# A change to a kernel

A Trainium2 kernel in raw Bass. Each change is traced through the code before it is run; then its result is given, and at the end why.

## The inputs

From the reference program:

~~~python
D_MODEL = 1024
BATCH = 1
SEQ = 256
DEPTH = 2
POOL_WINDOWS = (2, 4, 8, 16)
N_POOL_GROUPS = 4
POOL_GROUP_DIM = 64
POOL_WIDTH = N_POOL_GROUPS * POOL_GROUP_DIM
DIFF_HEADS = 6
DIFF_HEAD_DIM = 64
DIFF_V_DIM = 2 * DIFF_HEAD_DIM
DIFF_QK = 2 * DIFF_HEADS * DIFF_HEAD_DIM
DIFF_WIDTH = DIFF_HEADS * DIFF_V_DIM
DIFF_QBLOCK = 128
CONV_CH = 256
CONV_WIDTH = 31
MOBA_HEADS = 6
MOBA_HEAD_DIM = 128
MOBA_WIDTH = MOBA_HEADS * MOBA_HEAD_DIM
MOBA_BLOCK = 256
MOBA_TOPK = 3
MOBA_QCHUNK = 16
MIX_WIDTH = POOL_WIDTH + DIFF_WIDTH
AB_IN = POOL_WIDTH + 2 * DIFF_QK + DIFF_WIDTH
CD_IN = 2 * CONV_CH + 3 * MOBA_WIDTH
D_FF = -(-8 * D_MODEL // (3 * 256)) * 256
N_AB = (DEPTH + 1) // 2
N_CD = DEPTH // 2
EPS = 1e-6
NEG = -1e30
kernel_name = "hybrid_pool_diffattn_conformer_moba_trunk"
_drawn_inputs = setup_inputs
def setup_inputs(seed: int = 0) -> dict:
    key = jax.random.key(seed)
    ks = jax.random.split(key, 20)
    f32 = jnp.float32
    def nrm(k, shape, s):
        return jax.random.normal(k, shape, f32) * s
    return {
        "x": nrm(ks[0], (BATCH, SEQ, D_MODEL), 1.0),
        "norm_mix_g": 1.0 + nrm(ks[1], (DEPTH, D_MODEL), 0.02),
        "norm_ffn_g": 1.0 + nrm(ks[2], (DEPTH, D_MODEL), 0.02),
        "norm_final_g": 1.0 + nrm(ks[3], (D_MODEL,), 0.02),
        "ab_w_in": nrm(ks[4], (N_AB, D_MODEL, AB_IN), D_MODEL ** -0.5),
        "ab_w_out": nrm(ks[5], (N_AB, MIX_WIDTH, D_MODEL), MIX_WIDTH ** -0.5),
        "pool_w": nrm(ks[6], (N_AB, N_POOL_GROUPS, POOL_GROUP_DIM, POOL_GROUP_DIM), POOL_GROUP_DIM ** -0.5),
        "pool_scale": 1.0 + nrm(ks[7], (N_AB, POOL_WIDTH), 0.02),
        "diff_lambda": nrm(ks[8], (N_AB, 4, DIFF_HEAD_DIM), 0.1),
        "diff_subln_g": 1.0 + nrm(ks[9], (N_AB, DIFF_V_DIM), 0.02),
        "cd_w_in": nrm(ks[10], (N_CD, D_MODEL, CD_IN), D_MODEL ** -0.5),
        "cd_w_out": nrm(ks[11], (N_CD, MIX_WIDTH, D_MODEL), MIX_WIDTH ** -0.5),
        "conv_w": nrm(ks[12], (N_CD, CONV_WIDTH, CONV_CH), CONV_WIDTH ** -0.5),
        "conv_b": nrm(ks[13], (N_CD, CONV_CH), 0.02),
        "conv_ln_g": 1.0 + nrm(ks[14], (N_CD, CONV_CH), 0.02),
        "conv_ln_b": nrm(ks[15], (N_CD, CONV_CH), 0.02),
        "ffn_w_gate": nrm(ks[16], (DEPTH, D_MODEL, D_FF), D_MODEL ** -0.5),
        "ffn_w_up": nrm(ks[17], (DEPTH, D_MODEL, D_FF), D_MODEL ** -0.5),
        "ffn_w_down": nrm(ks[18], (DEPTH, D_FF, D_MODEL), D_FF ** -0.5),
    }
def setup_inputs(seed=0):
    import zlib
    import numpy as np
    out = dict(_drawn_inputs(seed))
    spreads = {}
    factors = {'norm_ffn_g': 3.253,
     'norm_final_g': 3.013,
     'pool_scale': 7.182,
     'diff_subln_g': 3.933,
     'conv_b': 5.781,
     'conv_ln_g': 8.0,
     'conv_ln_b': 8.0}
    for name, (base, spread) in spreads.items():
        noise = np.random.default_rng([zlib.crc32(name.encode()), seed]).standard_normal(out[name].shape)
        drawn = base * np.exp(spread * noise) if base else spread * noise
        out[name] = __import__('jax').numpy.asarray(drawn.astype(out[name].dtype))
    for name, factor in factors.items():
        out[name] = (out[name] * factor).astype(out[name].dtype)
    return out
~~~

## The kernel

This version passes the check below. Parts that the changes do not touch are left out, as marked.

~~~python
import math
from contextlib import ExitStack
import concourse.bass as bass
from concourse import mybir
F32 = mybir.dt.float32
F32R = mybir.dt.float32r
BF16 = mybir.dt.bfloat16
ALU = mybir.AluOpType
ACT = mybir.ActivationFunctionType
AX_X = mybir.AxisListType.X
P = 128
HALVES = 2
# ... lines 13 to 18 left out
CONSTS_MADE = MASK_MADE + 1 + sum(1 + (w - 1) for w in POOL_WINDOWS)
CONV_SWISHED = 5
SLAB = 2048
PARTED = 4
FIRST_SLABS = 2
FIRST_PARTS = 3
RAW_SLOTS = 3
# ... lines 26 to 29 left out
NCH = 11
SEVEN_AT = ((4, 8), (4, 8))
SPARE = RAW_SLOTS
EARLY = SPARE + 1
def before(l, i):
    return i - 2 if i - 2 in SEVEN_AT[l] else i - 1
def half_of_acts(l, i):
# ... lines 37 to 89 stand in the diff
                for n in range(2):
                    slab(("up", l, i, n))
# ... lines 92 to 97 stand in the diff
QK_PAIR_BANKS = (4, 5)
Q_FIRST = (0, 3)
R_BANK = 2
SCORE_BANKS = ((0, 1, 2), (0, 1, 2), (6, 4, 5))
PROB_T_BANKS = ((6, 7), (6, 2), (6, 4))
# ... lines 103 to 105 left out
def trunk(nc, x, x_cols, norm_mix_g, norm_ffn_g, norm_final_g, params_in, slabs, out):
    SEQ, D = x.shape
    KC = D // P
# ... lines 109 to 115 left out
    HALFD = D // 2
    assert SEQ == 2 * P and D == 1024 and DFF == NCH * 256 and POOL == 256 and CONV == 256
    loads, preps, place = places()
# ... lines 119 to 125 left out
    def up_slab(l, i):
        return place["up", l, i, 0]
    def down_slab(l, i):
        return place["down", l, i]
    def seven_no(l, i):
        return len(SEVEN_AT[0]) * l + SEVEN_AT[l].index(i)
    def ends_mixed(l, a):
        return l == 0 and a == NCH - 3
# ... lines 134 to 136 left out
    with ctx:
        def sb(name, shape, dt=F32):
            return ctx.enter_context(nc.sbuf_tensor(name, shape, dt))
        def sem(name):
            return ctx.enter_context(nc.semaphore(name))
        raw = sb("raw", [P, RAW_SLOTS, SLAB])
# ... lines 143 to 154 left out
        ident = sb("ident", [P, P])
# ... lines 156 to 171 left out
        with ExitStack() as mixing:
            def mix_sb(name, shape):
                return mixing.enter_context(nc.sbuf_tensor(name, shape, F32))
# ... lines 175 to 183 left out
        spare = sb("spare", [P, SLAB])
        forms = spare[:, :].rearrange("p (h k t) -> p h k t", h=HALVES, k=KC)
        bank = ctx.enter_context(nc.psum_tensor("bank", [P, 8, 512], F32))
# ... lines 187 to 206 left out
        tmp_a = work[:, 4:8, :].rearrange("p (n b) k -> p n (b k)", b=2)
        xT_hi, xT_lo = (xT[:, :, s, :, :].rearrange("p k n t -> p n k t") for s in range(2))
        act_sb = work[:, 0:4, :].rearrange("p (n b) k -> p n (b k)", b=2)
        gate_up = work[:, 4:12, :].rearrange("p (n m b) k -> p n m (b k)", n=2, m=2)
        actT_hi = yT_hi[:, :, 0:6, :]
# ... lines 212 to 218 stand in the diff
        u_even = branch[:, 2:4, 0:UPAD + SEQ]
        u_odd = xn[:, 0:2 * (UPAD + SEQ)].rearrange("p (b t) -> p b t", b=2)
        dT = u_sb
        ones = probT[:, 0, 0, :]
        qT, kT = qk_sb[:, 0, :, :], qk_sb[:, 1, :, :]
# ... lines 224 to 241 left out
        raw_loaded = [sem(f"raw_loaded{i}") for i in range(EARLY + 1)]
        block_sum = sem("block_sum")
# ... lines 244 to 248 left out
        seven_copied = sem("seven_copied")
        seven_added = sem("seven_added")
        half_loaded = [sem(f"half_loaded{i}") for i in range(PARTED - FIRST_SLABS)]
# ... lines 252 to 256 left out
        slab_used = sem("slab_used")
# ... lines 258 to 305 left out
        up_done = sem("up_done")
        silu_done = sem("silu_done")
        act_ready = sem("act_ready")
        act_t = sem("act_t")
        summed = sem("summed")
        at_hi = sem("at_hi")
        at_lo = sem("at_lo")
# ... lines 313 to 316 left out
        def pow_no(kind, a, b=0):
            return POWS.index((kind, a, b)) + 1
        def slot(s):
            return s % SLOTS
        def raw_of(r, c=slice(0, SLAB)):
# ... lines 322 to 331 stand in the diff
        def up_no(l, i):
            return (len(EDGE) + 2) * l + EDGE.index(i) + 1
        def last_up_no(q):
            return len(EDGE) + q + 1
        def turn_no(l, n):
# ... lines 337 to 344 stand in the diff
                + 2 * (i - len(EDGE) - 2 * sum(a < i for a in SEVEN_AT[l])) + q + 1
        def part_no(s, p=0):
            return FIRST_SLABS * p + s + 1 if s < FIRST_SLABS else FIRST_SLABS * (FIRST_PARTS - 1) + s + 1
        block = ctx.enter_context(nc.Block())
        @block.sync
        def _(sp):
            def load(n):
                key, r, free = loads[n]
                for what, count in free or ():
                    sp.wait_ge({"lo": lo_ready, "forms": forms_ready, "sum": block_sum}[what], count)
                for b in range(2):
                    c = slice(b * SLAB // 2, (b + 1) * SLAB // 2)
                    sp.dma_start(raw_of(r, c), piece(n, c.start, c.stop)).then_inc(raw_loaded[r], 16)
            def load_first():
                for p in range(FIRST_PARTS):
                    if p == 0:
                        sp.dma_start(raw[:, 0, 0:256], piece(0, 0, 256)).then_inc(first_half_loaded, 16)
                    for s in range(FIRST_SLABS):
# ... lines 363 to 366 left out
                        sp.dma_start(raw[:, s, c], piece(s, c.start, c.stop)).then_inc(first_loaded[FIRST_PARTS * s + p], 16)
# ... lines 368 to 371 left out
                for s in range(FIRST_SLABS):
                    for c0 in range(FIRST_PARTS * 512, SLAB, 256):
                        sp.dma_start(raw[:, s, c0:c0 + 256], piece(s, c0, c0 + 256)).then_inc(raw_loaded[s], 16)
                sp.dma_start(rest_of(4, KC), cols_of(4, KC)).then_inc(cols_loaded[3], 16)
            def load_seconds():
                for b in range(2):
                    c = slice(b * SLAB // 2, (b + 1) * SLAB // 2)
                    for n in range(FIRST_SLABS, PARTED):
                        key, r, free = loads[n]
# ... lines 381 to 420 left out
        def _(pool):
            made = [0]
            def step(ins):
                made[0] += 1
                ins.then_inc(consts, 1)
                pool.wait_ge(consts, made[0])
# ... lines 427 to 453 left out
        def _(act):
            A = nc.scalar.activation
            def split_hi(s):
                r, made = preps[s]
                act.wait_ge(raw_loaded[r], made)
                if s >= SLOTS:
                    act.wait_ge(slab_used, s - SLOTS + 1)
                c = slice((FIRST_PARTS * 512 if s < FIRST_SLABS else SLAB // 2) if s < PARTED else 0, SLAB)
                A(w_hi[:, s % SLOTS, c], raw_of(r, c), ACT.Copy).then_inc(hi_ready, 1)
            def split_sum_hi(l, i, name):
                s = place[name, l, i]
                act.wait_ge(block_sum, 4 * seven_no(l, i) + SUMS.index(name) + 1)
                act.wait_ge(slab_used, s - SLOTS + 1)
                A(w_hi[:, s % SLOTS, :], raw_of(preps[s][0]), ACT.Copy).then_inc(hi_ready, 1)
# ... lines 468 to 603 left out
            def mix1_act():
# ... lines 605 to 664 left out
                A(yT_hi[:, :, 0:2, :].rearrange("p h c t -> p c h t"),
                  conv_acc.rearrange("p c (h t) -> p c h t", h=2), ACT.Copy, scale=0.5).then_inc(branch_act, 1)
# ... lines 667 to 680 left out
            def last_scale(half):
# ... lines 682 to 684 left out
                A(h[:, half, c], gained[:, 1 - half, :], ACT.Copy, scale=rstd[:, half:half + 1]).then_inc(last_scaled, 1)
            def ffn_act(l):
                U = 2 * NCH * l
                def silu(i, half, p):
                    if half == 0:
                        act.wait_ge(up_done, up_no(l, i))
                    else:
                        act.wait_ge(slab_used, up_slab(l, i) + 2)
                    A(tmp_t[:, p, :], bank[:, 4 + p, 0:256], ACT.Silu).then_inc(silu_done, 1)
                def at_hi_evac(n, p, ip, half):
                    act.wait_ge(act_t, turn_no(l, n))
                    A(actT_hi[:, half, 2 * ip:2 * ip + 2, :].rearrange("p k t -> p (k t)"),
                      bank[:, 6 + p, 0:256], ACT.Copy).then_inc(at_hi, 1)
# ... lines 698 to 702 left out
                for b in range(2):
                    act.wait_ge(xt_lo, norm_no(2 * l + 1, 0, b) + 1)
                    A(forms[:, 0, 4 * b:4 * b + 4, :], bank[:, 6 + b, :].rearrange("p (k t) -> p k t", k=4),
                      ACT.Copy).then_inc(x_kept, 1)
# ... lines 707 to 718 left out
                def pair_low(i, q):
                    if l == 0 and i == NCH - 1:
                        act.wait_ge(up_done, last_up_no(q))
                    else:
                        act.wait_ge(slab_used, up_slab(l, i) + q + 1)
                    act.wait_ge(act_ready, U + 2 * i + q - 1)
                    b = 4 + 2 * q
                    A(gate_up[:, q, :, :], bank[:, b:b + 2, SEQ:2 * SEQ], ACT.Copy).then_inc(low_copied, 1)
                def gate_silu(n, q):
                    act.wait_ge(summed, sum_no(l, n))
                    A(act_sb[:, q, :], gate_up[:, q, 0, :], ACT.Silu).then_inc(silu_done, 1)
                def act_hi(n, q, ip):
                    act.wait_ge(act_ready, U + n + 1)
                    A(actT_hi[:, :, 2 * ip + q, :], act_sb[:, q, :].rearrange("p (h t) -> p h t", h=HALVES),
                      ACT.Copy).then_inc(at_hi, 1)
                def chunk(i, p):
# ... lines 735 to 738 left out
                    split_hi(s + 1)
# ... lines 740 to 743 left out
                    split_hi(s + 2)
                    gate_silu(2 * i + 1, 1)
                    act_hi(2 * i + 1, 1, p)
                def second_before_seven(i, p):
                    a = i + 2
                    pair_low(i, 0)
                    split_hi(up_slab(l, i + 1) + 1)
                    gate_silu(2 * i, 0)
                    split_hi(place["down", l, i])
                    act_hi(2 * i, 0, p)
                    if i == 2:
                        forms_split()
                    pair_low(i, 1)
# ... lines 757 to 798 stand in the diff
                    seven_hi(a, 1)
                    seven_silu(a, 2)
                    if ends_mixed(l, a):
                        split_hi(up_slab(l, a + 2) + 1)
                        seven_silu(a, 3)
                    else:
                        seven_silu(a, 3)
                        split_hi(up_slab(l, a + 2) + 1)
                    seven_hi(a, 2)
                    seven_hi(a, 3)
                    split_hi(place["down", l, a])
                for i in range(2, NCH - 1):
                    if i + 1 in SEVEN_AT[l]:
                        chunk_before_seven(i, half_of_acts(l, i))
                    elif i + 2 in SEVEN_AT[l]:
                        if i == 2 or in_seven(l, i - 1):
                            split_hi(up_slab(l, i + 1))
                        second_before_seven(i, half_of_acts(l, i))
# ... lines 817 to 853 left out
            A(w_hi[:, 0, 0:256], raw[:, 0, 0:256], ACT.Copy).then_inc(first_half_hi, 1)
# ... lines 855 to 872 left out
        def _(dve):
# ... lines 874 to 879 left out
            def split_lo(s):
                dve.wait_ge(hi_ready, s + 1)
                c = slice((FIRST_PARTS * 512 if s < FIRST_SLABS else SLAB // 2) if s < PARTED else 0, SLAB)
                V.tensor_tensor(w_lo[:, s % SLOTS, c], raw_of(preps[s][0], c),
                                w_hi[:, s % SLOTS, c].bitcast(F32), ALU.subtract).then_inc(lo_ready, 1)
# ... lines 885 to 900 left out
            def cols_los(*ks):
                for k in ks:
                    if k == 0:
                        dve.wait_ge(cols_loaded[0], 16)
                        for half in range(HALVES):
                            V.tensor_scalar(xT_hi[:, half, 0, :], x_in[0][:, half * P:(half + 1) * P], gcol[:, 0:1],
                                            None, ALU.mult).then_inc(col0_hi, 1)
# ... lines 908 to 983 left out
            def norm_lo(st, half, blocks=(0, 1)):
                for b in blocks:
                    dve.wait_ge(xt_hi, norm_no(st, half, b) + 1)
                    hi, lo = (t[:, half, 4 * b:4 * b + 4, :] for t in (xT_hi, xT_lo))
# ... lines 988 to 1030 left out
            def reciprocals(j):
                dve.wait_ge(exp_done, 2 * (3 + j) + 2)
                both = lambda t: t[:, :].rearrange("p (q m) -> p q m", q=2)[:, :, 0:2]
# ... lines 1034 to 1071 left out
            def prepare():
                dve.wait_ge(params_loaded, 16)
                prod = lam_in[:, :, :].rearrange("p (a b) n -> p a b n", b=2)
                link(V.tensor_tensor(prod[:, :, 0, :], prod[:, :, 0, :], prod[:, :, 1, :], ALU.mult))
                V.reduce_sum(lam_t[:, 0:2], prod[:, :, 0, :], AX_X).then_inc(lam_exp, 1)
                link(V.memset(coef[:, :], 1.0))
                link(V.tensor_scalar(subg[:, :], subg[:, :], 1.0 - LAM_INIT, None, ALU.mult))
                link(V.tensor_scalar(chan_half[:, :, :], chan[:, :, TAPS + 1:TAPS + 3], 0.5, None, ALU.mult))
# ... lines 1080 to 1160 left out
            def mix1_dve():
# ... lines 1162 to 1218 left out
                V.tensor_scalar(meansq[:, 2:4], mv[:, :, 1], EPS, None, ALU.add).then_inc(pow_asked, 1)
# ... lines 1220 to 1236 left out
                V.scalar_tensor_tensor(conv_acc[:, :, :], conv_in[:, :, 0:SEQ], 1.0, conv_acc[:, :, :],
                                       ALU.add, ALU.mult).then_inc(branch_dve, 1)
# ... lines 1239 to 1246 left out
            def ffn_dve(l):
                U = 2 * NCH * l
                def activate(n, p):
                    dve.wait_ge(silu_done, U + n + 1)
                    V.tensor_tensor(tmp_a[:, p, :], bank[:, 4 + p, 256:512], tmp_t[:, p, :], ALU.mult)\
                        .then_inc(act_ready, 1)
                def at_lo_evac(n, np_, ip, half):
                    dve.wait_ge(at_hi, U + n + 1)
                    hi = actT_hi[:, half, 2 * ip:2 * ip + 2, :].rearrange("p k t -> p (k t)")
                    lo = actT_lo[:, half, 2 * ip:2 * ip + 2, :].rearrange("p k t -> p (k t)")
                    V.tensor_tensor(lo, bank[:, 6 + np_, 0:256], hi.bitcast(F32), ALU.subtract).then_inc(at_lo, 1)
                def make_forms():
                    n = KC // 2
                    a11, a12, a21, a22 = (forms[:, h, k:k + n, :] for h in (1, 0) for k in (0, n))
# ... lines 1261 to 1266 left out
                    V.tensor_tensor(a12, a12, a11, ALU.subtract).then_inc(forms_made, 1)
# ... lines 1268 to 1300 left out
                def pair_sum(i, q):
                    b = 4 + 2 * q
                    if l == 1 and i == NCH - 1:
                        dve.wait_ge(slab_used, up_slab(l, i) + q + 1)
                        V.reduce_sum(gate_up[:, q, :, :], bank[:, b:b + 2, :].rearrange("p m (s t) -> p m t s", s=2),
                                     AX_X).then_inc(summed, 1)
                    else:
                        dve.wait_ge(low_copied, 2 * (len(LOW_AT[0]) if l else 0) + 2 * LOW_AT[l].index(i) + q + 1)
                        V.tensor_tensor(gate_up[:, q, :, :], bank[:, b:b + 2, 0:SEQ], gate_up[:, q, :, :],
                                        ALU.add).then_inc(summed, 1)
                def swiglu(n, q):
                    dve.wait_ge(silu_done, U + n + 1)
                    V.tensor_tensor(act_sb[:, q, :], act_sb[:, q, :], gate_up[:, q, 1, :], ALU.mult)\
                        .then_inc(act_ready, 1)
                def act_lo(n, q, ip):
                    dve.wait_ge(at_hi, U + n + 1)
                    V.tensor_tensor(actT_lo[:, :, 2 * ip + q, :], act_sb[:, q, :].rearrange("p (h t) -> p h t", h=HALVES),
                                    actT_hi[:, :, 2 * ip + q, :].bitcast(F32), ALU.subtract).then_inc(at_lo, 1)
                def chunk(i, p):
                    s = up_slab(l, i) + 3
                    pair_sum(i, 0)
                    split_lo(s)
                    swiglu(2 * i, 0)
                    split_lo(s + 1)
# ... lines 1325 to 1328 left out
                    split_lo(s + 2)
                    swiglu(2 * i + 1, 1)
                    act_lo(2 * i + 1, 1, p)
                def split_forms():
                    dve.wait_ge(forms_hi_ready, l + 1)
                    V.tensor_tensor(forms_lo[:, :, :, :], forms[:, :, :, :], forms_hi[:, :, :, :].bitcast(F32),
# ... lines 1335 to 1345 stand in the diff
                def second_before_seven(i, p):
                    a = i + 2
                    pair_sum(i, 0)
                    split_lo(up_slab(l, i + 1) + 1)
                    swiglu(2 * i, 0)
                    split_lo(down_slab(l, i))
                    act_lo(2 * i, 0, p)
                    if i == 2:
                        split_forms()
                    pair_sum(i, 1)
                    seven_lo(a, "b11")
# ... lines 1357 to 1429 stand in the diff
                        chunk_before_seven(i, half_of_acts(l, i))
                    elif i + 2 in SEVEN_AT[l]:
                        if i == 2 or in_seven(l, i - 1):
                            split_lo(up_slab(l, i + 1))
                        second_before_seven(i, half_of_acts(l, i))
                    elif i in SEVEN_AT[l]:
                        seven(i)
                    elif not in_seven(l, i):
                        chunk(i, half_of_acts(l, i))
                        if i + 3 in SEVEN_AT[l]:
                            split_lo(up_slab(l, i + 2))
                last = NCH - 1
                nxt, st = place["end", l], 2 * l + 2
                if l == 0:
                    if ends_mixed(l, before(l, last)):
                        split_lo(down_slab(l, before(l, last)))
# ... lines 1446 to 1487 left out
            ffn_dve(1)
        @block.tensor
        def _(pe):
            T = nc.tensor
# ... lines 1492 to 1501 stand in the diff
                     midway=None):
                per = KC // slabs
                for k in range(KC):
                    if k == KC // 2 and midway:
                        midway()
# ... lines 1507 to 1510 left out
                    hi, lo = w_part(static + k // per, (k % per) * width, width)
                    last = split_product(bank[:, b, 0:width], xT_hi[:, half, k, :], xT_lo[:, half, k, :],
                                         hi, lo, k == 0, k == KC - 1)
                    if release and k % per == per - 1:
                        last.then_inc(slab_used, 1)
                if not release:
                    last.then_inc(done, 1)
            def first_units():
# ... lines 1519 to 1525 left out
                for k in range(KC):
                    for u in range(2):
                        t, b0 = u + 2 * (k // 4), 4 + 2 * u
                        w1, w2 = w_part(t, (k % 4) * 512, 512)
# ... lines 1530 to 1553 left out
                        if k % 4 == 3:
                            last.then_inc(slab_used, 1)
# ... lines 1556 to 1570 left out
            def qk_tile(j, sub, b, c, ks=range(KC), release=False):
                s = NAT[0] + 2 * j
                for k in ks:
                    if k % 4 == 0:
                        pe.wait_ge(lo_ready, s + k // 4 + 1)
                    hi, lo = w_part(s + k // 4, (k % 4) * 512 + sub * P, P)
                    last = split_product(bank[:, b, c:c + 256], hi, lo, xT_hi[:, :, k, :], xT_lo[:, :, k, :],
                                         k == 0, k == KC - 1)
                    if release and k % 4 == 3:
                        last.then_inc(slab_used, 1)
                return last
            def qk_pair_tile(j, sub):
# ... lines 1583 to 1589 left out
                for k in range(KC):
                    hi, _ = w_part(s + k // 4, (k % 4) * 512 + sub * P, P)
                    T.matmul(bank[:, b, :], hi, xT[:, k, :, :, :], start=k == 0, stop=False)
                for k in range(KC):
                    _, lo = w_part(s + k // 4, (k % 4) * 512 + sub * P, P)
                    last = T.matmul(bank[:, b, 0:SEQ], lo, xT_hi[:, :, k, :], start=False, stop=k == KC - 1)
                    if sub == 3 and k % 4 == 3:
                        last.then_inc(slab_used, 1)
                if sub < 3:
                    last.then_inc(tile_done, 1)
            def first_qk_chunk():
                (q0, kb), q1 = QK_BANKS[0], Q_FIRST[1]
                first, second = range(KC // 2), range(KC // 2, KC)
# ... lines 1603 to 1701 left out
            def rows_product(s, static, half, b, act_hi, act_lo, first, last_slab, slabs=1, release=None):
                pe.wait_ge(lo_ready, s + 1)
                for k in range(2):
                    hi, lo = w_part(static, k * D + b * HALFD, HALFD)
# ... lines 1706 to 1837 left out
            def ffn(l):
                U, f, e = 2 * NCH * l, ffn0[l], NCH - 1
                def up(i, half, n, static, st=None, midway=None):
                    if n >= 2:
                        pe.wait_ge(act_ready, U + n - 1)
                    unit(up_slab(l, i), static, half, 4 + i,
                         release=half == 1, done=up_done, st=st, midway=midway)
                def transposes(n, p):
                    pe.wait_ge(act_ready, U + n + 1)
                    if n >= 2:
                        pe.wait_ge(at_lo, U + n - 1)
# ... lines 1849 to 1852 left out
                def down(i, n, static, half, ip, first=False, final=False, between=None, blocks=(0, 1), slabs=1, release=None):
                    pe.wait_ge(at_lo, U + n + 1)
                    for b in blocks:
                        rows_product(down_slab(l, i), static, half, b, actT_hi[:, half, 2 * ip:2 * ip + 2, :],
                                     actT_lo[:, half, 2 * ip:2 * ip + 2, :], first, final, slabs, release)
                        if b == 0 and between:
                            between()
# ... lines 1860 to 1874 left out
                def pair(s, static, b, done=None, between=None):
                    pe.wait_ge(lo_ready, s + 1)
                    for m in range(2):
                        if m and between:
                            between()
                        for k in range(KC):
                            hi, _ = w_part(static, 2 * k * P + m * P, P)
                            T.matmul(bank[:, b + m, :], hi, xT[:, k, :, :, :], start=k == 0, stop=False)
                        for k in range(KC):
                            _, lo = w_part(static, 2 * k * P + m * P, P)
                            last = T.matmul(bank[:, b + m, 0:SEQ], lo, xT_hi[:, :, k, :], start=False, stop=k == KC - 1)
                    last.then_inc(done or slab_used, 1)
                def chunk(i, halves=(0, 1)):
                    s, d = up_slab(l, i), before(l, i)
# ... lines 1889 to 1891 left out
                    else:
                        pe.wait_ge(act_ready, U + 2 * i - 1)
                    pair(s, s, 4)
                    if paired:
                        pe.wait_ge(summed, sum_no(l, 2 * i - 1))
                    else:
                        pe.wait_ge(at_lo, U + 2 * i)
# ... lines 1899 to 1915 stand in the diff
                    (s2, s4), (s3, s1) = (tuple((forms_hi[:, h, k:k + n, :], forms_lo[:, h, k:k + n, :]) for k in (0, n))
# ... lines 1917 to 1953 stand in the diff
                    elif not in_seven(l, i):
                        chunk(i, (0,) if l == 0 and i == e - 1 else (0, 1))
                def final_by_tiles(half):
                    a_hi, a_lo = (t[:, half, 2 * LAST_ACT[l]:2 * LAST_ACT[l] + 2, :] for t in (actT_hi, actT_lo))
                    pe.wait_ge(lo_ready, down_slab(l, e) + 1)
                    for k in range(2):
                        pe.wait_ge(at_lo, U + 2 * e + 1 + k)
                        for b in range(2):
                            hi, lo = w_part(down_slab(l, e), k * D + b * HALFD, HALFD)
                            last = split_product(bank[:, 2 * half + b, :], a_hi[:, k, :], a_lo[:, k, :], hi, lo,
# ... lines 1964 to 1966 left out
                d, used = before(l, e), up_done if l == 0 else slab_used
                if not ends_mixed(l, d):
                    pe.wait_ge(act_ready, U + 2 * e - 1)
                    pair(up_slab(l, e), up_slab(l, e), 4, used)
                pe.wait_ge(at_lo, U + 2 * e)
                pair(up_slab(l, e) + 1, up_slab(l, e) + 1, 6, used)
                down(d, 2 * e - 1, down_slab(l, d), 0, half_of_acts(l, d))
                final_by_tiles(0)
                if l == 0:
# ... lines 1976 to 1979 left out
                    down(e, 2 * e + 1, down_slab(l, e), 1, LAST_ACT[l], final=True,
                         between=lambda: norm_transposes(st + 1, 0, (1,)))
                else:
# ... lines 1983 to 1986 left out
                    for c in (0, 256):
                        for k in range(2):
                            hi, lo = w_part(down_slab(l, e), k * D + HALFD + c, 256)
                            o = bank[:, 4, 0:256] if c else bank[:, 3, 0:256]
                            last = split_product(o, a_hi[:, k, :], a_lo[:, k, :], hi, lo, c > 0 and k == 0, k == 1)
                        last.then_inc(slab_used if c else edge_done, 1)
# ... lines 1993 to 1998 left out
def kernel(**inputs):
# ... lines 2000 to 2024 left out
    for l in range(2):
# ... lines 2026 to 2036 left out
        gate, up, down = (a[k][l] for k in ("ffn_w_gate", "ffn_w_up", "ffn_w_down"))
        def block(i, j):
            return columns(4 * j, 4, (gate, 256 * i, 256), (up, 256 * i, 256))
        for key, _, _ in places()[0]:
# ... lines 2041 to 2054 left out
    for name in _INS:
        t = _np.ascontiguousarray(a[name])
        arrays[f"in_{name}"] = t
        args.append(nc.dram_tensor(f"in_{name}", t.shape, _mybir.dt.from_np(t.dtype), kind="ExternalInput").ap())
    args.append(nc.dram_tensor("out", a["x"].shape, _mybir.dt.float32, kind="ExternalOutput").ap())
# ... lines 2060 to 2062 left out
~~~

## The check

Each version is built for the chip and then run in the instruction-level simulator with its race detector on. The run must end, and the outputs must be finite and agree with the reference within bounds. A version can fail by a data race, a semaphore race, a deadlock, NaN or inf, wrong values, a read of memory that it has not written, or a refusal by the build. The simulator fills memory that was never written with NaN and refuses most reads of bytes that still belong to an earlier tile.

## Change 1, to the kernel above

~~~diff
--- before.py
+++ after.py
@@ -37,53 +37,61 @@
     return (i + sum(i - 2 >= a for a in SEVEN_AT[l])) % 2
 def places():
     loads, preps, place = [], [], {}
-    ring, counts = list(range(RAW_SLOTS)) + [EARLY], [0] * (EARLY + 1)
-    free = [None] * (EARLY + 1)
+    counts = [0] * (EARLY + 1)
+    freed = {r: (0, []) for r in range(RAW_SLOTS)}
+    freed[EARLY] = (0, [])
     units = 0
-    def load(key, r):
+    def load(key):
         n = len(loads)
+        r = min(freed, key=lambda q: freed[q][0])
+        _, waits = freed.pop(r)
         counts[r] += 16 if FIRST_SLABS <= n < PARTED else 16 * LOADS
-        loads.append((key, r, free[r]))
+        loads.append((key, r, waits))
         return r, counts[r]
     def prepare(key, r, made):
         place[key] = len(preps)
         preps.append((r, made))
-        free[r] = [("lo", len(preps))]
+    def free(r, *more):
+        freed[r] = (len(preps), [("lo", len(preps))] + list(more))
     def slab(key):
-        r = ring.pop(0)
-        ring.append(r)
-        prepare(key, *load(key, r))
+        r, made = load(key)
+        prepare(key, r, made)
+        if r != EARLY:
+            free(r)
     for l in range(2):
         place["mix", l] = len(preps)
         for n in range(NAT[l] + 6):
             slab(("mix", l, n))
-            if len(loads) == PARTED:
-                ring.remove(EARLY)
         place["out", l] = len(preps)
         for n in range(4):
             slab(("out", l, n))
+        spare = (len(preps) + 1, [("lo", place["down", 0, NCH - 2] + 1)] if l else [])
         for i in range(NCH):
             if i in SEVEN_AT[l]:
-                x, y, z = ring
                 if i == SEVEN_AT[l][0]:
-                    free[SPARE] = (free[SPARE] or []) + [("forms", l + 1)]
-                b11 = load(("block", l, i, 0), x)
-                b12 = load(("block", l, i + 1, 0), y)
-                b22 = load(("block", l, i + 1, 1), z)
-                down = load(("down", l, i - 1), SPARE)
-                prepare(("b11", l, i), *b11)
+                    freed[SPARE] = (spare[0] + 99, spare[1] + [("forms", l + 1)])
+                x, x_made = load(("block", l, i, 0))
+                y, y_made = load(("block", l, i + 1, 0))
+                z, z_made = load(("block", l, i + 1, 1))
+                d, d_made = load(("down", l, before(l, i)))
+                prepare(("b11", l, i), x, x_made)
+                prepare(("t3", l, i), y, None)
+                prepare(("t2", l, i), y, None)
+                prepare(("down", l, before(l, i)), d, d_made)
+                free(d)
+                e, e_made = load(("block", l, i, 1))
+                place["raw", l, i] = ((x, x_made), (y, y_made), (z, z_made), (e, e_made))
                 prepare(("t1", l, i), x, None)
-                prepare(("t3", l, i), y, None)
-                prepare(("t2", l, i), x, None)
-                b21 = load(("block", l, i, 1), y)
-                place["raw", l, i] = (b11, b12, b22, b21)
-                prepare(("down", l, i - 1), *down)
-                prepare(("b22", l, i), *b22)
-                prepare(("b21", l, i), *b21)
-                free[y].append(("sum", 4 * units + 4))
-                prepare(("t4", l, i), x, None)
-                prepare(("down", l, i + 1), *load(("down", l, i + 1), SPARE))
-                ring[:] = [z, y, x]
+                free(x)
+                d, d_made = load(("down", l, i + 1))
+                prepare(("b21", l, i), e, e_made)
+                prepare(("b22", l, i), z, z_made)
+                free(z)
+                free(e, ("sum", 4 * units + 4))
+                prepare(("t4", l, i), y, None)
+                free(y)
+                prepare(("down", l, i + 1), d, d_made)
+                free(d)
                 units += 1
                 continue
             if i - 1 not in SEVEN_AT[l]:
@@ -92,6 +100,7 @@
                 if i:
                     slab(("down", l, before(l, i)))
         slab(("down", l, NCH - 1))
+        freed.pop(SPARE, None)
         place["end", l] = len(preps)
     return loads, preps, place
 QK_BANKS = ((0, 1), (4, 5), (4, 5))
@@ -212,7 +221,8 @@
         actT_lo = yT_lo[:, :, 0:6, :]
         sum_a, sum_b, sum_c, sum_d = (
             [work[:, 4 * j:4 * j + 4, :].rearrange("p b k -> p (b k)") for j in (1, 2, 0)] + [xn[:, 0:HALFD]])
-        seven_out = (sum_c, sum_b, sum_a, sum_d)
+        SEVEN_COPIED = (("b11", sum_a), ("t2", sum_d), ("t1", sum_b))
+        seven_out = (sum_b, sum_a, sum_c[:, 0:256], sum_d)
         seven_tmp = [xn[:, HALFD + 256 * j:HALFD + 256 * j + 256] for j in range(2)]
         UPAD = 16
         u_in = branch[:, 0:2, 0:UPAD + SEQ]
@@ -322,10 +332,9 @@
             return spare[:, c] if r == SPARE else early[:, c] if r == EARLY else raw[:, r, c]
         def norm_no(st, half=0, b=0):
             return 4 * (st - 1) + 2 * half + b
-        SUMS = ("t1", "t3", "t2", "t4")
+        SUMS = ("t3", "t2", "t1", "t4")
         LOW_AT = [[i for i in range(2, NCH - l) if not in_seven(l, i)] for l in range(2)]
-        SEVEN_HALF, SEVEN_CHUNK, SEVEN_TURN_BANK = (0, 1, 1, 0), (1, 1, 0, 0), (7, 4, 7, 6)
-        LAST_TURN_BANK = (7, 4, 6, 7)
+        SEVEN_HALF, SEVEN_CHUNK = (0, 1, 1, 0), (1, 0, 1, 0)
         EDGE = (0, 1)
         LAST_ACT = (2, half_of_acts(1, NCH - 1))
         TURNED = [2 * j + half for j in EDGE for half in range(HALVES)]
@@ -337,8 +346,8 @@
             return len(TURNED) * l + 4 * (len(SEVEN_AT[0]) if l else 0) + TURNED.index(n) + 1
         def seven_turn_no(l, i, j):
             return len(TURNED) * (l + 1) + 4 * seven_no(l, i) + j + 1
-        def turn_bank(l, a, j):
-            return (LAST_TURN_BANK if ends_mixed(l, a) else SEVEN_TURN_BANK)[j]
+        def turned(j):
+            return bank[:, 7, 256 * (j % 2):256 * (j % 2) + 256]
         def sum_no(l, n):
             i, q = divmod(n, 2)
             return (2 * (NCH - len(EDGE)) - 4 * len(SEVEN_AT[0])) * l \
@@ -757,42 +766,50 @@
                     split_hi(place["b11", l, a])
                     gate_silu(2 * i + 1, 1)
                     act_hi(2 * i + 1, 1, p)
-                    split_sum_hi(l, a, "t1")
+                    split_sum_hi(l, a, "t3")
                 def chunk_before_seven(i, p):
                     a = i + 1
                     pair_low(i, 0)
                     gate_silu(2 * i, 0)
-                    split_sum_hi(l, a, "t3")
+                    split_sum_hi(l, a, "t2")
                     act_hi(2 * i, 0, p)
                     pair_low(i, 1)
-                    split_sum_hi(l, a, "t2")
+                    split_hi(place["down", l, i])
                     gate_silu(2 * i + 1, 1)
                     act_hi(2 * i + 1, 1, p)
                 def forms_split():
                     act.wait_ge(forms_made, l + 1)
                     A(forms_hi[:, :, :, :], forms[:, :, :, :], ACT.Copy).then_inc(forms_hi_ready, 1)
-                def seven_copy(a):
-                    act.wait_ge(slab_used, place["b11", l, a] + 1)
-                    act.wait_ge(act_ready, U + 2 * a - 1)
-                    A(sum_a, bank[:, 4, :], ACT.Copy).then_inc(seven_copied, 1)
+                def seven_copy(a, m):
+                    name, o = SEVEN_COPIED[m]
+                    act.wait_ge(slab_used, place[name, l, a] + 1)
+                    if m != 1:
+                        act.wait_ge(act_ready, U + 2 * a - 1 + (m == 2))
+                    A(o, bank[:, 4, :], ACT.Copy).then_inc(seven_copied, 1)
                 def seven_silu(a, j):
-                    act.wait_ge(seven_added, 7 * seven_no(l, a) + (4, 5, 6, 7)[j])
+                    if j == 2:
+                        act.wait_ge(slab_used, place["b22", l, a] + 1)
+                    else:
+                        act.wait_ge(seven_added, 3 * seven_no(l, a) + (1, 2, 0, 3)[j])
                     if j >= 2:
                         act.wait_ge(act_ready, U + 2 * a + j - 1)
-                    A(seven_tmp[j % 2], seven_out[j][:, 0:256], ACT.Silu).then_inc(silu_done, 1)
+                    A(seven_tmp[j % 2], (bank[:, 4, :] if j == 2 else seven_out[j])[:, 0:256], ACT.Silu)\
+                        .then_inc(silu_done, 1)
                 def seven_hi(a, j):
                     act.wait_ge(act_t, seven_turn_no(l, a, j))
                     half, ip = SEVEN_HALF[j], half_of_acts(l, a + SEVEN_CHUNK[j])
-                    A(actT_hi[:, half, 2 * ip:2 * ip + 2, :].rearrange("p k t -> p (k t)"),
-                      bank[:, turn_bank(l, a, j), 0:256], ACT.Copy).then_inc(at_hi, 1)
+                    A(actT_hi[:, half, 2 * ip:2 * ip + 2, :].rearrange("p k t -> p (k t)"), turned(j),
+                      ACT.Copy).then_inc(at_hi, 1)
                 def seven(a):
-                    split_hi(place["down", l, a - 1])
-                    seven_copy(a)
+                    seven_copy(a, 0)
+                    split_sum_hi(l, a, "t1")
+                    split_hi(place["b21", l, a])
+                    seven_copy(a, 1)
                     split_hi(place["b22", l, a])
-                    split_hi(place["b21", l, a])
                     split_sum_hi(l, a, "t4")
+                    seven_copy(a, 2)
+                    split_hi(place["down", l, a + 1])
                     seven_silu(a, 0)
-                    split_hi(place["down", l, a + 1])
                     seven_silu(a, 1)
                     split_hi(up_slab(l, a + 2))
                     seven_hi(a, 0)
@@ -1335,11 +1352,13 @@
                                     ALU.subtract).then_inc(forms_ready, 1)
                 def block_add(a, m):
                     raws = place["raw", l, a]
-                    for r, made in ((raws[0], raws[1]), (raws[2],), (), (raws[3],))[m]:
+                    for r, made in ((raws[1], raws[2]), (raws[0],), (), (raws[3],))[m]:
                         dve.wait_ge(raw_loaded[r], made)
+                    if m == 2:
+                        dve.wait_ge(block_sum, 4 * seven_no(l, a) + 2)
                     x, y, z, e = (raw_of(r) for r, _ in raws)
-                    o, p, q = ((x, y, x), (y, z, y), (x, z, x), (x, e, x))[m]
-                    V.tensor_tensor(o, p, q, ALU.subtract).then_inc(block_sum, 1)
+                    o, p, q = ((y, z, y), (y, y, x), (x, z, y), (y, e, y))[m]
+                    V.tensor_tensor(o, p, q, ALU.add if m == 1 else ALU.subtract).then_inc(block_sum, 1)
                 def seven_lo(a, *names):
                     for name in names:
                         split_lo(place[name, l, a])
@@ -1357,73 +1376,60 @@
                     swiglu(2 * i + 1, 1)
                     block_add(a, 0)
                     act_lo(2 * i + 1, 1, p)
-                    block_add(a, 1)
                 def chunk_before_seven(i, p):
                     a = i + 1
+                    seven_lo(a, "t3")
                     pair_sum(i, 0)
-                    seven_lo(a, "t1")
+                    block_add(a, 1)
                     swiglu(2 * i, 0)
                     block_add(a, 2)
                     act_lo(2 * i, 0, p)
-                    seven_lo(a, "t3")
+                    seven_lo(a, "t2")
                     pair_sum(i, 1)
-                    seven_lo(a, "t2")
+                    split_lo(down_slab(l, i))
                     swiglu(2 * i + 1, 1)
                     act_lo(2 * i + 1, 1, p)
                 def seven_add(a, m):
-                    name, b, o, i = (("t2", 6, sum_d, sum_a), ("t1", 5, sum_b, sum_d), ("t3", 7, sum_d, sum_d),
-                                     ("t1", 5, sum_c, sum_d), ("b22", 4, sum_b, sum_b), ("b21", 5, sum_a, sum_a),
-                                     ("t4", 6, sum_d, sum_d))[m]
+                    dve.wait_ge(slab_used, place[("t1", "b21", "t4")[m], l, a] + 1)
                     if m == 0:
-                        dve.wait_ge(seven_copied, seven_no(l, a) + 1)
-                    if m in (1, 3):
-                        dve.wait_ge(seven_added, 7 * seven_no(l, a) + m)
-                    dve.wait_ge(slab_used, place[name, l, a] + 1)
-                    V.tensor_tensor(o, bank[:, b, :], i, ALU.add).then_inc(seven_added, 1)
+                        dve.wait_ge(seven_copied, 3 * seven_no(l, a) + 3)
+                    o, b = ((sum_b, 6), (sum_a, 5), (sum_d, 6))[m]
+                    V.tensor_tensor(o, bank[:, b, :], o, ALU.add).then_inc(seven_added, 1)
                 def seven_gate(a, j):
                     n = U + 2 * a + j + 1
-                    both = seven_out[j]
+                    both = bank[:, 4, :] if j == 2 else seven_out[j]
                     dve.wait_ge(silu_done, n)
-                    V.tensor_tensor(both[:, 0:256], seven_tmp[j % 2], both[:, 256:512], ALU.mult).then_inc(act_ready, 1)
+                    V.tensor_tensor(seven_out[j][:, 0:256], seven_tmp[j % 2], both[:, 256:512], ALU.mult)\
+                        .then_inc(act_ready, 1)
                 def seven_act_lo(a, j):
                     dve.wait_ge(at_hi, U + 2 * a + j + 1)
                     half, ip = SEVEN_HALF[j], half_of_acts(l, a + SEVEN_CHUNK[j])
                     hi, lo = (t[:, half, 2 * ip:2 * ip + 2, :].rearrange("p k t -> p (k t)") for t in (actT_hi, actT_lo))
-                    V.tensor_tensor(lo, bank[:, turn_bank(l, a, j), 0:256], hi.bitcast(F32),
-                                    ALU.subtract).then_inc(at_lo, 1)
+                    V.tensor_tensor(lo, turned(j), hi.bitcast(F32), ALU.subtract).then_inc(at_lo, 1)
                 def seven(a):
-                    split_lo(down_slab(l, a - 1))
-                    seven_lo(a, "b22")
+                    seven_lo(a, "t1")
                     block_add(a, 3)
-                    seven_lo(a, "b21")
+                    seven_lo(a, "b21", "b22", "t4")
                     seven_add(a, 0)
+                    split_lo(down_slab(l, a + 1))
+                    seven_gate(a, 0)
                     seven_add(a, 1)
-                    seven_add(a, 2)
-                    seven_add(a, 3)
-                    seven_lo(a, "t4")
-                    seven_gate(a, 0)
-                    seven_add(a, 4)
+                    split_lo(up_slab(l, a + 2))
                     seven_gate(a, 1)
-                    split_lo(down_slab(l, a + 1))
                     seven_act_lo(a, 0)
                     seven_act_lo(a, 1)
-                    seven_add(a, 5)
+                    seven_gate(a, 2)
+                    seven_add(a, 2)
                     if ends_mixed(l, a):
-                        split_lo(up_slab(l, a + 2))
-                        seven_add(a, 6)
-                        seven_gate(a, 2)
                         seven_gate(a, 3)
                         split_lo(up_slab(l, a + 2) + 1)
                         seven_act_lo(a, 2)
                         seven_act_lo(a, 3)
                         return
-                    seven_add(a, 6)
-                    seven_gate(a, 2)
                     seven_gate(a, 3)
-                    split_lo(up_slab(l, a + 2))
                     seven_act_lo(a, 2)
+                    split_lo(up_slab(l, a + 2) + 1)
                     seven_act_lo(a, 3)
-                    split_lo(up_slab(l, a + 2) + 1)
                     split_lo(down_slab(l, a))
                 for i in range(2, NCH - 1):
                     if i + 1 in SEVEN_AT[l]:
@@ -1492,10 +1498,10 @@
             def keep_warm(n):
                 for _ in range(n):
                     T.matmul(bank[:, 5, 0:P], ones, ones, start=True, stop=True)
-            def split_product(o, st_hi, st_lo, mv_hi, mv_lo, first, last):
-                T.matmul(o, st_hi, mv_lo, start=first, stop=False)
-                T.matmul(o, st_hi, mv_hi, start=False, stop=False)
-                return T.matmul(o, st_lo, mv_hi, start=False, stop=last)
+            def split_product(o, st_hi, st_lo, mv_hi, mv_lo, first, last, onto=False):
+                T.matmul(o, st_hi, mv_lo, start=first, stop=False, skip_group_check=onto)
+                T.matmul(o, st_hi, mv_hi, start=False, stop=False, skip_group_check=onto)
+                return T.matmul(o, st_lo, mv_hi, start=False, stop=last, skip_group_check=onto)
             def w_part(s, c0, n):
                 return w_hi[:, slot(s), c0:c0 + n], w_lo[:, slot(s), c0:c0 + n]
             def unit(s, static, half, b, width=512, slabs=2, release=False, done=None, st=None,
@@ -1899,17 +1905,18 @@
                     pair(s + 1, s + 1, 6)
                     for half in halves:
                         down(d, 2 * i - 1, down_slab(l, d), half, half_of_acts(l, d))
-                def product(name, a, b, hi, lo, midway=None):
+                def product(name, a, b, hi, lo, midway=None, onto=False):
                     s, n = place[name, l, a], KC // 2
                     pe.wait_ge(lo_ready, s + 1)
                     for k in range(n):
                         if k == 1 and midway:
                             midway()
                         w1, w2 = w_part(s, k * 512, 512)
-                        last = split_product(bank[:, b, :], hi[:, k, :], lo[:, k, :], w1, w2, k == 0, k == n - 1)
+                        last = split_product(bank[:, b, :], hi[:, k, :], lo[:, k, :], w1, w2, not onto and k == 0, k == n - 1, onto)
                     last.then_inc(slab_used, 1)
                 def seven(a):
-                    b, c = a + 1, 7 * seven_no(l, a)
+                    b, d = a + 1, before(l, a)
+                    copied, added = 3 * seven_no(l, a), 3 * seven_no(l, a)
                     n = KC // 2
                     (a11, a12), (_, a22) = (tuple((xT_hi[:, h, k:k + n, :], xT_lo[:, h, k:k + n, :]) for k in (0, n))
                                             for h in (1, 0))
@@ -1917,37 +1924,40 @@
                                           for h in (1, 0))
                     def turn(j):
                         pe.wait_ge(act_ready, U + 2 * a + j + 1)
+                        if j >= 2:
+                            pe.wait_ge(at_lo, U + 2 * a + j - 1)
                         for k in range(2):
-                            last = T.transpose(bank[:, turn_bank(l, a, j), k * P:(k + 1) * P],
-                                               seven_out[j][:, k * P:(k + 1) * P], ident[:, :])
+                            last = T.transpose(turned(j)[:, k * P:(k + 1) * P], seven_out[j][:, k * P:(k + 1) * P],
+                                               ident[:, :])
                         last.then_inc(act_t, 1)
+                    def turns(*js):
+                        def turn_all():
+                            for j in js:
+                                turn(j)
+                        return turn_all
                     pe.wait_ge(summed, sum_no(l, 2 * a - 2))
                     product("b11", a, 4, *a11)
                     pe.wait_ge(forms_ready, l + 1)
-                    product("t1", a, 5, *s1)
                     pe.wait_ge(summed, sum_no(l, 2 * a - 1))
-                    product("t3", a, 7, *s3)
-                    product("t2", a, 6, *s2)
+                    product("t3", a, 6, *s3)
+                    pe.wait_ge(seven_copied, copied + 1)
+                    product("t2", a, 4, *s2, onto=True)
                     for half in range(HALVES):
-                        down(a - 1, 2 * a - 1, down_slab(l, a - 1), half, half_of_acts(l, a - 1))
-                    pe.wait_ge(seven_copied, seven_no(l, a) + 1)
-                    product("b22", a, 4, *s4)
-                    pe.wait_ge(seven_added, c + 4)
+                        down(d, 2 * a - 1, down_slab(l, d), half, half_of_acts(l, d))
+                    pe.wait_ge(seven_copied, copied + 2)
+                    product("t1", a, 4, *s1, onto=True)
                     product("b21", a, 5, *a12)
-                    def first_turns():
-                        turn(0)
-                        turn(1)
-                    def last_turns():
-                        turn(2)
-                        turn(3)
-                    product("t4", a, 6, *a22, midway=first_turns)
+                    pe.wait_ge(seven_copied, copied + 3)
+                    product("b22", a, 4, *s4, onto=True)
+                    pe.wait_ge(seven_added, added + 1)
+                    product("t4", a, 6, *a22, midway=turns(0, 1), onto=True)
                     down(b, 2 * a, down_slab(l, b), 0, half_of_acts(l, b))
                     if ends_mixed(l, a):
-                        pe.wait_ge(at_lo, U + 2 * a + 2)
-                        pe.wait_ge(seven_added, c + 6)
-                        pair(up_slab(l, e), up_slab(l, e), 4, up_done, last_turns)
+                        pe.wait_ge(act_ready, U + 2 * a + 3)
+                        pair(up_slab(l, e), up_slab(l, e), 4, up_done, turns(2, 3))
                     else:
-                        down(b, 2 * a + 1, down_slab(l, b), 1, half_of_acts(l, b), between=last_turns)
+                        turn(2)
+                        down(b, 2 * a + 2, down_slab(l, b), 1, half_of_acts(l, b), between=turns(3))
                 for i in range(2, e):
                     if i in SEVEN_AT[l]:
                         seven(i)
~~~

### Trace

1. Hunks in order.
 - `places()`: the ring becomes a `freed` map. The seven-product unit gets preps b11, t3, t2, down(a-1), t1, b21, b22, t4, down(a+1). SPARE joins the rotation.
 - `SEVEN_COPIED`, `seven_out`: sums in `work` and `xn`; output 2 is `sum_c[:, 0:256]`.
 - `SUMS`, `SEVEN_CHUNK` are reordered. `turn_bank` (banks 7, 4, 7, 6, or 7, 4, 6, 7) becomes `turned(j)`: bank 7, columns 0:256 or 256:512.
 - ACT: split order, three `seven_copy`, and `seven_silu(2)` reading bank 4.
 - DVE: `block_add` operands, three `seven_add`, new gate order.
 - PE: `onto=True` products into banks 4 and 6, `turns`, new waits.

2. Do the block sums keep their values? Take x=b11, y=b12, z=b22, e=b21. The old sums were t1=b12-b11, t3=b22-b12, t2=b22-b12+b11, t4=b21-t2. New m0 gives y=z-y=t3, m1 gives y=y+x=t2, m2 gives x=z-y=b12-b11=t1, and m3 gives y=e-y=t4. All four agree. m1 overwrites y after `seven_lo(a, "t3")`, which waits for the ACT split. That split waited for `block_sum`, so m1's read of y is ordered too. m2 has its own wait for count +2.

3. Do the outputs match?
 - Bank 4 runs b11, +t2, +t1, +b22. The copies are sum_a=b11, sum_d=b11+t2, sum_b=b11+t2+t1.
 - The adds give sum_b+t3, sum_a+b21 and sum_d+(t3+t4). These are the old j=0, j=2 and j=3.
 - Bank 4 at the end is the old j=1. `SEVEN_CHUNK = (1, 0, 1, 0)` with halves (0,1,1,0) matches the swap.
 - The first product in bank 4 (b11) and in bank 6 (t3) has start set. The Trainium skill's PSUM page says a later matmul without it adds where the written bit is set, so the chains are sound.

4. Are bank 4 and bank 6 reads ordered with the additions? t2 waits for copied+1, t1 for +2, b22 for +3. t4 waits for added+1, after `seven_add(a, 0)` reads bank 6. b21 in bank 5 follows the wait on `summed` for 2a-2. The next mixed pair on bank 4 waits for act_ready 2a+3, which is the gate reading bank 4. These accesses are closed by those waits.

5. Slots of raw memory. The first four loads take 0, 1, 2, EARLY as before. At a=4 the three raw slots become x, y, z, and down(3) takes SPARE with a `forms` wait. It is freed after its lo split, so e takes SPARE. down(5) takes x after t1. z is freed after b22, y after t4, and e carries `("sum", 4 * units + 4)`. Each reuse waits for its last DVE reader.

6. Split order for a=4. With b11=B: t3 B+1, t2 B+2, down B+3, t1 B+4, b21 B+5, b22 B+6, t4 B+7, down(a+1) B+8, up(a+2) B+9. ACT and DVE both walk this order, and PE uses it in the same order. `SLOTS` is left out. Trying 3: B+9 needs b22 used. PE is then inside t4 waiting for `turn(1)`, with b22 complete, so ACT proceeds. B+7 needs t1 used, which needs copy 1, issued earlier. B+6 needs down(a-1) used, and its activations are ready. No cycle appears at 3.

7. Sum buffers. sum_a covers gate_up q=0 and waits for act_ready 2a-1. sum_b covers q=1 and waits for 2a. The j=2 gate writes act_sb q=0, whose last readers are finished: `act_lo` runs on DVE before the j=0 gate, which raises act_ready 2a+1, silu 2 waits for that count and the j=2 gate for silu 2, and `act_hi` is ordered through `at_hi`. Silu 2 waits for act_ready 2a+1 before reusing seven_tmp[0].

8. Waits around the second half. In the ordinary case, `turn(2)` is followed by `down(b, 2 * a + 2, ...)`, which waits for at_lo 2a+3, the j=2 lo. `turn(3)` therefore comes after both reads of turned(2). The data for half 1 of chunk a+1 is j=2, so the count is right.

9. Now bank 7 for j=0 and j=1. `turn(0)` writes columns 0:256 and raises act_t; ACT's `seven_hi(a, 0)` reads them. `turn(1)` writes 256:512 of the same bank, partitions 0 to 127. Its waits are act_ready U+2a+2, and at_lo only `if j >= 2`. Nothing makes it wait for at_hi or at_lo of j=0.

10. Does another semaphore supply that order? act_ready 2a+2 is raised by `seven_gate(a, 1)`. DVE issues `split_lo(up_slab(l, a + 2))`, `seven_gate(a, 1)`, `seven_act_lo(a, 0)`. The gate waits only for silu 1, which ACT issues before `seven_hi(a, 0)`. When the gate completes, PE is free to start `turn(1)` (writes bank 7) while DVE starts `seven_act_lo(a, 0)` (reads bank 7, other half). Both follow from the same event and no edge joins them. Byte ranges are disjoint; bank and quadrants are equal.

11. The removed lines gave turn 0 bank 7 and turn 1 bank 4, so that pair was separated. A second meeting follows: ACT's `seven_hi(a, 1)` waits for turn 1 while DVE's `seven_act_lo(a, 0)` may still read bank 7.

12. Mixed end, l=0, a=8: `turns(2, 3)` runs inside `pair`. `turn(3)` waits for act_ready 2a+4 and at_lo 2a+2, neither of which covers hi(2) or lo(2). ACT reads columns 0:256 while PE may write 256:512 of bank 7. The old table had 6 and 7 here.

13. Does disjoint data excuse it? The Trainium skill's PSUM page says collisions go by bank and quadrant, even for disjoint columns, and that software must guard them by semaphore. The printed tail also puts the two 256-column halves in bank 3 and bank 4.

14. Weighing. The arithmetic, slot and wait counts hold, and no deadlock shows. The one open fault is the unordered sharing of bank 7, first met at l=0, a=4 between `turn(1)` and the evacuation of turn 0, and again in the mixed end. The forecast is a data race as a PSUM bank conflict. If the detector goes by bytes only, the version would be expected to pass.

Verdict before the run: it fails with a data race (chance of passing: 45 in 100).

### Result

The version failed with a data race.

~~~text
PsumBankConflict: PSUM bank conflict (core 0): PE WRITE(bank) and the earlier Activation READ(bank) both use PSUM bank 7, partitions 0-31, and nothing orders them: the earlier instruction is Activation instruction #152 and engine PE is only synchronized with Activation instructions through #151.
Prior Instruction I-793 : ACT Activation wait:S[act_t]>=5 out=[dt.float32r@yT_hi_set+256:[[2048, 128], [1, 256]]] in=[dt.float32@bank_set+3584:[[4096, 128], [1, 256]], 0, 1, 0] func=ActivationFunctionType.Copy  update:S[at_hi]++1
Current Instruction I-3683 :  PE Matmult wait:S[act_ready]>=10 out=[dt.float32@bank_set+3840:[[4096, 128], [1, 128]]] in=[dt.float32@ident_set:[[128, 128], [1, 128]], dt.float32@work_set+512:[[1536, 128], [1, 128]]] start_tensor_calc=True stop_tensor_calc=True is_transpose=True tile_size=(128, 128) tile_position=(0, 0) 
~~~

## Trying a fix

Step 9 found it: `act_t>=5` is `seven_hi(4, 0)` reading bank 7, `act_ready>=10` is `turn(1)` writing at +3840. Step 12 names `turn(3)`. Each turn must wait for `at_lo` of the previous one, which follows its ACT read; the shared bank can then stay.

~~~diff
--- before.py
+++ after.py
@@ -1925,6 +1925,5 @@
                     def turn(j):
                         pe.wait_ge(act_ready, U + 2 * a + j + 1)
-                        if j >= 2:
-                            pe.wait_ge(at_lo, U + 2 * a + j - 1)
+                        pe.wait_ge(at_lo, U + 2 * a + j)
                         for k in range(2):
                             last = T.transpose(turned(j)[:, k * P:(k + 1) * P], seven_out[j][:, k * P:(k + 1) * P],
~~~

For j = 1, 2, 3 the count U + 2a + j includes the previous turn's DVE read, which itself waited for the ACT read, so all bank 7 uses become serial, the two readers included. For j = 0 an earlier `down` already waited for it. No cycle shows: `turn(3)` in the mixed end already needed the split before `seven_act_lo(a, 2)`. The left-out tail and slot reuse, hidden until now, are the remaining risk. Chance of passing: 82 in 100.

The patched version passed the check.

The run confirms that the wait closes the bank 7 conflict with the counts in place; the patched version was not run on a chip. It cures the fault, giving up the overlap of turn 1, and of turn 3 in the mixed end, with the previous evacuation. The waits for j = 0 and 2 add nothing: `seven_gate(a, 2)` already follows `seven_act_lo(a, 1)`. Outside the mixed end the wait for j = 3 adds nothing either, because `down(b, 2 * a + 2, ...)` waits for the same count before `turn(3)`. "Each turn must wait" is too strong: separate banks would also do. It is also not so that `turn(3)` in the mixed end already needed the split just before `seven_act_lo(a, 2)`. Without the patch it needed only ACT's `split_hi(up_slab(l, a + 2) + 1)`, which stands before `seven_silu(a, 3)`. The patch adds DVE's `split_lo` of that slab, whose only wait is for that `split_hi`, so it makes no cycle.

## Why change 1 failed

The deciding rule is the check's: it goes by bank and partitions, so a write and a read by two engines in one bank and the same partitions fail when unordered, even at disjoint columns. The Trainium skill's PSUM page agrees: such a collision ends with error 1004 and mostly wrong read data. The results on a chip could be wrong in that way; the failing version was not run on one. Before the change, `SEVEN_TURN_BANK` gave turns 0 and 1 banks 7 and 4.

The trace in hindsight. The forecast was right, and step 9 decided it. Step 10 is incomplete in "Both follow from the same event": DVE's `seven_act_lo(a, 0)` also waits for at_hi 9, raised by ACT's `seven_hi(a, 0)`. That ACT read is the reader the message names, so step 10 traced the later reader. The result settles step 14's doubt: the check goes by bank and partitions, not bytes. Step 6 rested on a guessed `SLOTS` of 3. The read-against-read meeting in step 11 and the mixed-end sharing in step 12 were real by the code, but the failing run's message names neither. In the patched version the `at_lo` wait orders both.

To carry over. When a change puts the outputs of separate steps into one PSUM bank, check that any two accesses to that bank by different engines in the same 32-partition quadrant are ordered, directly or through other waits. This holds at disjoint columns, and for two reads as well as for a write and a read.
